# A change to a kernel

A Trainium2 kernel in raw Bass. Each change is traced through the code before it is run; then its result is given, and at the end why.

## The inputs

From the reference program:

~~~python
D_MODEL = 1024
BATCH = 1
SEQ = 512
DEPTH = 2
DEC_BATCH = 8
DEC_SEQ = 4
PAST_LEN = 512
PAGE_SIZE = 128
N_A_LAYERS = DEPTH // 2
N_B_LAYERS = DEPTH - N_A_LAYERS
CHUNK = 128
E_A = 2 * D_MODEL
N_GROUPS_A = 8
GROUP_A = E_A // N_GROUPS_A
N_HEADS = 16
HEAD_DIM = 64
E_B = N_HEADS * HEAD_DIM
Q_BLOCK = 128
PLE_DIM = 256
SB_BIAS_INIT = -7.0
EPS = 1e-6
kernel_name = "yoco_gmlp_stickbreaking_step"
_drawn_inputs = setup_inputs
def setup_inputs(seed: int = 0) -> dict:
    key = jax.random.key(seed)
    ks = jax.random.split(key, 24)
    f32 = jnp.float32
    n_pages = PAST_LEN // PAGE_SIZE
    n_used = DEC_BATCH * n_pages
    n_pool = n_used + n_used // 4
    nrm = lambda k, shape, s: (jax.random.normal(k, shape, f32) * s).astype(f32)
    page_table = jax.random.permutation(ks[4], n_pool)[:n_used].reshape(DEC_BATCH, n_pages).astype(jnp.int32)
    return {
        "x_prompt": nrm(ks[0], (BATCH, SEQ, D_MODEL), 1.0),
        "x_sample": nrm(ks[1], (DEC_BATCH, DEC_SEQ, D_MODEL), 1.0),
        "cache_k": nrm(ks[2], (n_pool, PAGE_SIZE, N_HEADS, HEAD_DIM), 1.0),
        "cache_v": nrm(ks[3], (n_pool, PAGE_SIZE, N_HEADS, HEAD_DIM), 1.0),
        "page_table": page_table,
        "p_prompt": nrm(ks[5], (DEPTH, BATCH, SEQ, PLE_DIM), 1.0),
        "p_sample": nrm(ks[6], (DEPTH, DEC_BATCH, DEC_SEQ, PLE_DIM), 1.0),
        "g_norm": 1.0 + nrm(ks[7], (DEPTH, D_MODEL), 0.02),
        "w_in_a": nrm(ks[8], (N_A_LAYERS, D_MODEL, 3 * E_A), D_MODEL ** -0.5),
        "ln_v_g": 1.0 + nrm(ks[9], (N_A_LAYERS, E_A), 0.02),
        "ln_v_b": nrm(ks[10], (N_A_LAYERS, E_A), 0.02),
        "w_spatial": nrm(ks[11], (N_A_LAYERS, N_GROUPS_A, CHUNK, CHUNK), CHUNK ** -0.5),
        "b_spatial": nrm(ks[12], (N_A_LAYERS, N_GROUPS_A, CHUNK), 0.02),
        "w_out_a": nrm(ks[13], (N_A_LAYERS, E_A, D_MODEL), 0.5 * E_A ** -0.5),
        "g_kv": 1.0 + nrm(ks[14], (D_MODEL,), 0.02),
        "w_kv": nrm(ks[15], (D_MODEL, 2 * E_B), D_MODEL ** -0.5),
        "w_in_b": nrm(ks[16], (N_B_LAYERS, D_MODEL, 2 * E_B), D_MODEL ** -0.5),
        "w_out_b": nrm(ks[17], (N_B_LAYERS, E_B, D_MODEL), E_B ** -0.5),
        "b_sb": SB_BIAS_INIT + nrm(ks[22], (N_B_LAYERS, N_HEADS), 0.1),
        "w_ple": nrm(ks[18], (DEPTH, PLE_DIM, D_MODEL), 0.5 * PLE_DIM ** -0.5),
        "g_ple": 1.0 + nrm(ks[19], (DEPTH, D_MODEL), 0.02),
        "w_ple_gate": nrm(ks[20], (DEPTH, D_MODEL, D_MODEL), D_MODEL ** -0.5),
        "g_final": 1.0 + nrm(ks[21], (D_MODEL,), 0.02),
    }
def setup_inputs(seed=0):
    import zlib
    import numpy as np
    out = dict(_drawn_inputs(seed))
    spreads = {}
    factors = {'cache_k': 24.12,
     'g_norm': 2.781,
     'ln_v_g': 7.79,
     'ln_v_b': 7.985,
     'b_spatial': 8.0,
     'g_kv': 8.229,
     'b_sb': 64.0,
     'g_ple': 64.0,
     'g_final': 7.525,
     'cache_v': 8.0,
     'w_in_b': 8.0,
     'w_out_b': 8.0}
    for name, (base, spread) in spreads.items():
        noise = np.random.default_rng([zlib.crc32(name.encode()), seed]).standard_normal(out[name].shape)
        drawn = base * np.exp(spread * noise) if base else spread * noise
        out[name] = __import__('jax').numpy.asarray(drawn.astype(out[name].dtype))
    for name, factor in factors.items():
        out[name] = (out[name] * factor).astype(out[name].dtype)
    return out
~~~

## The kernel

This version passes the check below. Parts that the changes do not touch are left out, as marked.

~~~python
from contextlib import ExitStack, contextmanager
import concourse.bass as bass
from concourse import mybir
F32 = mybir.dt.float32
F32R = mybir.dt.float32r
BF16 = mybir.dt.bfloat16
I32 = mybir.dt.int32
ACT = mybir.ActivationFunctionType
ALU = mybir.AluOpType
P = 128
SLOTS = 4
AHEAD = 3
EPS = 1e-6
FAR = -1e30
class Count:
    def __init__(self, start=0):
        self.before, self.here, self.reg, self.per = start, 0, None, 0
    def now(self, ahead=0):
        n = self.before + self.here + ahead
        return n if self.reg is None else self.reg * self.per + n
    def step(self, n=1):
        self.here += n
    def slot(self, ring, ahead=0):
        assert self.per % ring == 0
        return (self.before + self.here + ahead) % ring
    def lap(self, ring, ahead=0):
        assert self.per % ring == 0
        n = (self.before + self.here + ahead) // ring
        return n if self.reg is None else self.reg * (self.per // ring) + n
@contextmanager
def repeat(eng, turns, *counts):
    with eng.Fori(0, turns) as i:
        for c, per in counts:
            c.before, c.here, c.reg, c.per = c.before + c.here, 0, i, per
        yield i
        for c, per in counts:
            assert c.here == per, (c.here, per)
    for c, per in counts:
        c.before, c.here, c.reg, c.per = c.before + per * turns, 0, None, 0
def build(nc, x_prompt, x_sample, cache_k, cache_v, page_table, p_prompt, p_sample, g_norm, w_in_a, ln_v_g,
          ln_v_b, w_spatial, b_spatial, w_out_a, g_kv, w_kv, w_in_b, w_out_b, b_sb, w_ple, g_ple, w_ple_gate,
          g_final, y_prompt, y_sample, k_prompt, v_prompt, k_sample, v_sample, chunk_v_sample):
    D = g_kv.shape[0]
    TP = x_prompt.shape[1]
    NB, NQ = x_sample.shape[0], x_sample.shape[1]
    NS = NB * NQ
    T = TP + NS
    TH = T // 2
    KT = D // P
    E_A = ln_v_g.shape[1]
    NG = w_spatial.shape[1]
    NH = b_sb.shape[1]
    DH = D // NH
    NP = NH // 2
    QB = TP // P
    TT = QB + 1
    PLE = p_prompt.shape[3]
    PKT = PLE // P
    NPOOL = cache_k.shape[0]
# ... lines 60 to 65 stand in the diff
    w_out_a_v = w_out_a[0].rearrange("(hf kt p) n -> hf p kt n", p=P, hf=HALF)
    w_kv_v = w_kv.rearrange("(kt p) n -> p kt n", p=P)
    w_in_b_v = w_in_b[0].rearrange("(kt p) n -> p kt n", p=P)
# ... lines 69 to 76 left out
    ck_v = cache_k.rearrange("g t h d -> g t (h d)")
    cv_v = cache_v.rearrange("g t h d -> g t (h d)")
    N_AV = E_A // P
# ... lines 80 to 84 left out
    END_B = END_PL0 + 4 * NP
    END_BO = END_B + KT
    END = END_BO + N_PL
    with ExitStack() as ctx:
        def sem(name):
            return ctx.enter_context(nc.semaphore(name))
# ... lines 91 to 96 left out
        def place(name, shape, dt=F32, at=None):
            where = top[0] if at is None else at[0]
            t = nc.alloc_sbuf_tensor_at(name, shape, dt, offset=where)
            if at is None:
                top[0] += size(shape)
            else:
                at[0] += size(shape)
            return t
        ident = place("ident", [P, P])
        ones = place("ones", [P, P])
        negtri = place("negtri", [P, P])
        negones = place("negones", [P, P])
        rep = place("rep", [P, NB, NQ])
        blockdiag = place("blockdiag", [NS, NB, NQ])
        ident_b = place("ident_b", [P, P], BF16)
        unseen = place("unseen", [P, P], BF16)
        unseen_n = place("unseen_n", [NS, NH, NB, NQ], BF16)
# ... lines 114 to 119 stand in the diff
        ln_s = place("ln_s", [P, 4, TT])
        c0 = [0]
# ... lines 122 to 146 left out
        at = [x1_base]
# ... lines 148 to 154 left out
        at = [area]
# ... lines 156 to 167 left out
        at = [area]
        x_nat = place("x_nat", [P, TT, D], F32, at)
        at = [area]
# ... lines 171 to 178 left out
        at = [area]
# ... lines 180 to 187 left out
        absz = place("absz", [P, 2, TP], F32, at)
        relz = place("relz", [P, 2, TP], F32, at)
# ... lines 190 to 224 stand in the diff
        y_nat = place("y_nat", [P, TT, D], F32, at)
        ends.append(at[0])
        assert max(ends) <= nc.sbuf_usable_end, (max(ends), nc.sbuf_usable_end)
        sq_b = sq_a
        acc = [ctx.enter_context(nc.psum_tensor(f"acc{n}", [P, 2, 512], F32)) for n in range(2)]
        zb = [ctx.enter_context(nc.psum_tensor(f"zb{n}", [P, 512], F32)) for n in range(2)]
# ... lines 231 to 237 stand in the diff
            eng.wait_ge(semaphore, value)
        def rows(ap, n):
# ... lines 240 to 253 left out
        panel_done = sem("panel_done")
        turned = sem("turned")
        acc_read = sem("acc_read")
# ... lines 257 to 277 left out
        kv_out = [sem(f"kv_out{b}") for b in range(2)]
# ... lines 279 to 285 left out
        act_step = sem("act_step")
# ... lines 287 to 290 left out
        o_full = sem("o_full")
        o_read = sem("o_read")
# ... lines 293 to 301 stand in the diff
        softs_done = sem("softs_done")
        afters_done = sem("afters_done")
        ds_done = sem("ds_done")
        exps_done = sem("exps_done")
        os_full = sem("os_full")
        os_read = sem("os_read")
        y_scaled = sem("y_scaled")
        N_CONST = 18
        N_START = 1 + KT + 2
        ACC_UG = N_START + 2 * N_AV + 4
# ... lines 312 to 318 stand in the diff
            return slice(n, n + 1) if isinstance(n, int) else bass.ds(n, 1)
        def soft_at(kb):
            m = QB - 1 - kb
            return m * (m + 1) // 2 * P
        def bias_of(a, e):
            return bias[:, sl(a * 2 + e)]
        block = ctx.enter_context(nc.Block())
        @block.sync
        def _(sp):
            panel = Count()
            def load(src, view=None):
# ... lines 330 to 334 left out
                dst = raw[:, s, :, :]
                if view is not None:
                    dst = dst.rearrange("p (kt a) n -> p kt (a n)", kt=PKT)
                sp.dma_start(dst, src).then_inc(raw_in[s], 16)
# ... lines 339 to 343 left out
            for src, n in ((g_norm[0], KT), (g_norm[1], KT), (g_kv, KT), (g_ple[0], KT), (g_ple[1], KT),
                           (g_final, KT), (ln_v_g[0], E_A // P), (ln_v_b[0], E_A // P)):
                sp.dma_start(params[r:r + n, :], src.rearrange("(r c) -> r c", c=P)).then_inc(params_in, 16)
# ... lines 347 to 349 left out
            sp.dma_start(ws_nat[:, :, :], w_spatial[0].rearrange("g t s -> t g s")).then_inc(small_in, 16)
            sp.dma_start(bs_bc[:, :, 0:P], rows(b_spatial[0], P)).then_inc(small_in, 16)
# ... lines 352 to 357 stand in the diff
                    load(w_in_a_v[:, :, bass.ds(i * (SLOTS * P) + (E_A + (SLOTS + k) * P), P)])
            for hf in range(HALF):
                with repeat(sp, N_UG // SLOTS, (panel, SLOTS)) as i:
                    for k in range(SLOTS):
                        at0 = hf * D + (k // 2) * P + (k % 2) * 2 * E_A
                        load(w_in_a_v[:, :, bass.ds(i * (2 * P) + at0, P)])
                with repeat(sp, KT // SLOTS, (panel, SLOTS)) as i:
# ... lines 365 to 378 left out
            sp.wait_ge(vh_made, N_AV)
# ... lines 380 to 388 left out
            def store_pair(i, b):
                sp.wait_ge(acc_read, i * 6 + (ACC_B + 5 + 2))
                cs = bass.ds(i * P, P) if not isinstance(i, int) else slice(i * P, (i + 1) * P)
                sp.dma_start(kp_v[:, :, cs], k_nat[:, b, :, :]).then_inc(kv_out[b], 16)
                sp.dma_start(vp_v[:, :, cs], vb_nat[:, b, :, :]).then_inc(kv_out[b], 16)
            load_pair(0)
            load_pair(1)
            with repeat(sp, NP // 2 - 1, (panel, 8)) as m:
# ... lines 397 to 401 left out
            store_pair(NP - 2, 0)
            store_pair(NP - 1, 1)
# ... lines 404 to 430 stand in the diff
                sp.wait_ge(acc_read, ACC_Y + t + 1 + 2)
                if t < QB:
# ... lines 433 to 436 left out
            assert panel.now() == END
        @block.gpsimd
        def _(pool):
            panel, accs, sq_n, news, blk = Count(), Count(), Count(), Count(), Count()
            pool.memset(ident[:, :], 0.0).then_inc(const_set, 1)
            pool.memset(ones[:, :], 1.0).then_inc(const_set, 1)
            pool.memset(negones[:, :], -1.0).then_inc(const_set, 1)
            pool.memset(negtri[:, :], -1.0).then_inc(const_set, 1)
# ... lines 445 to 447 left out
            pool.memset(ws_ts[:, 0, 0, :], 0.0).then_inc(panel_done, SLOTS)
# ... lines 449 to 457 left out
            pool.affine_select(out=rep[:, :, :], in_=rep[:, :, :], compare_op=ALU.not_equal, fill=1.0, base=0,
                               pattern=[[0, NB], [-1, NQ]], channel_multiplier=1).then_inc(const_set, 1)
            pool.affine_select(out=blockdiag[:, :, :], in_=blockdiag[:, :, :], compare_op=ALU.is_ge, fill=0.0,
                               base=0, pattern=[[-NQ, NB], [0, NQ]], channel_multiplier=1).then_inc(const_set, 1)
# ... lines 462 to 549 left out
                def turn():
                    for k in range(2):
                        scale_next()
                        scale_next()
                        ytile.step()
                        pool.wait_ge(s_ready, ytile.now())
                        pool.tensor_tensor(u_r[:, :], u_r[:, :], s_t[:, :], ALU.mult).then_inc(us_done, 1)
                        pool.wait_ge(us_done, ytile.now())
                        pool.wait_ge(silu_done, ytile.now())
                        pool.tensor_tensor(s_t[:, :], u_r[:, :], g_r[:, :], ALU.mult).then_inc(y_made, 1)
# ... lines 560 to 593 left out
            pool.wait_ge(acc_read, ACC_S - 2 + 2)
            pool.memset(qbd[:, :, :, :], 0.0).then_inc(qbd_set, 1)
            pool.wait_ge(qbd_set, 1)
# ... lines 597 to 602 stand in the diff
                squares(n)
            embed()
        @block.scalar
        def _(act):
            panel, accs, news, roots = Count(), Count(), Count(), Count()
            def split_next():
                if panel.reg is None and panel.now() >= END:
# ... lines 610 to 612 left out
                act.wait_ge(panel_done, panel.now(1))
                nc.scalar.activation(w_hi[:, s, :, :], raw[:, s, :, :], ACT.Copy).then_inc(hi_made, 1)
                panel.step()
            def split_x(n, into, embedded=False):
# ... lines 617 to 622 left out
                nc.scalar.activation(act_hi[into][:, sl(n), :], h[:, sl(n), :], ACT.Copy).then_inc(x_hi, 1)
# ... lines 624 to 642 left out
            def mix_tile(j, jy):
                ytile.step()
                split_next()
                for t in range(TT):
                    n = P if t < QB else NS
                    ins = nc.scalar.activation(vhat[0:n, t, :], v_nat[0:n, t, bass.ds(j * P, P)], ACT.Identity,
# ... lines 649 to 696 left out
            def logs(n, a):
# ... lines 698 to 708 left out
                nc.scalar.activation(z, z, ACT.Ln, bias=1.0).then_inc(log_done, 1)
# ... lines 710 to 738 left out
            def out_hi(a):
                wait_apart(act, o_read, opair.now(2))
                nc.scalar.activation(act_hi[0][:, sl(a), 0:TP].rearrange("p a t -> p (a t)"), o_s[:, :], ACT.Copy)\
                    .then_inc(o_hi, 1)
            pair_step(0, 0, True, False, False)
            pair_step(1, 1, True, True, False)
            with repeat(act, NP // 2 - 1, (panel, 8), (blk, 4 * QB), (wblk, 4 * QB), (ah, 8 * QB), (accs, 12),
# ... lines 746 to 771 stand in the diff
                for k in range(SLOTS):
                    split_next()
# ... lines 774 to 777 left out
        def _(pe):
            panel, accs, blk = Count(), Count(), Count()
            def take_acc():
                pe.wait_ge(acc_read, accs.now(1))
                t = acc[accs.slot(2)]
                accs.step()
                return t
            def products(t, s, xh, xl, kts, start, stop):
                for kt in kts:
                    for wt, xt in ((w_hi, xh), (w_hi, xl), (w_lo, xh)):
                        for c in range(2):
                            mm = pe.matmul(t[:, c, 0:TH], wt[:, s, kt, :], xt[:, kt, c * TH:(c + 1) * TH],
# ... lines 790 to 792 left out
            def gemm(a):
# ... lines 794 to 796 left out
                products(t, s, act_hi[a], act_lo[a], range(KT), True, True).then_inc(panel_done, 1)
                panel.step()
            def turn_tokens(src):
# ... lines 800 to 802 left out
                pe.transpose(t[0:NS, 1, 0:P], src[:, TP:T], ident[:, :]).then_inc(turned, 1)
            def sum_squares():
                sums.step()
                pe.wait_ge(squared, sums.now() * KT)
                for c in range(2):
                    mm = pe.matmul(zb[c][:, 0:TH], ones[:, :], sumsq[:, c * TH:(c + 1) * TH], start=True, stop=True)
# ... lines 809 to 925 left out
            def values(n, par):
# ... lines 927 to 933 left out
                mm = pe.matmul(ob[par][r, kb * P:TP], vb_nat[:, par, kb, r], wts[:, n % 2, 0:w],
                               start=kb == QB - 1, stop=kb == 0, skip_group_check=True)
                if n == 2 * QB - 1:
                    mm.then_inc(o_full, 1)
            def pair_step(par, dense, att, prev):
                for n in range(2 * QB):
# ... lines 940 to 943 left out
                    if dense:
# ... lines 945 to 949 left out
                        mm = products(t, s, act_hi[1], act_lo[1], half, n % 2 == 0, n % 2 == 1)
                        if n % 2 == 1:
                            mm.then_inc(panel_done, 1)
# ... lines 953 to 959 left out
                if att and not dense:
                    after(2 * QB - 1)
                    values(2 * QB - 1, 1 - par)
            pair_step(0, True, False, False)
            pair_step(1, True, True, False)
            with repeat(pe, NP // 2 - 1, (panel, 8), (accs, 12), (blk, 4 * QB), (wblk, 4 * QB), (opair, 2)):
                pair_step(0, True, True, True)
# ... lines 967 to 1029 stand in the diff
                    gemm(0)
            embed(1, 1)
            sum_squares()
            pe.wait_ge(y_scaled, KT)
            for tt in range(TT):
                n = P if tt < QB else NS
                t = take_acc()
                for kt in range(KT):
                    mm = pe.transpose(t[0:n, kt // 4, (kt % 4) * P:(kt % 4 + 1) * P],
                                      y_t[:, kt, tt * P:tt * P + n], ident[:, :])
                mm.then_inc(turned, 1)
            assert panel.now() == END
        @block.vector
        def _(dve):
            panel, done, accs, turns, own, xt = Count(), Count(), Count(), Count(), Count(), Count()
# ... lines 1045 to 1052 left out
            def product():
                done.step()
                dve.wait_ge(panel_done, done.now(SLOTS))
# ... lines 1056 to 1058 left out
            def turn():
                turns.step()
                dve.wait_ge(turned, turns.now())
                t = acc[accs.slot(2)]
                accs.step()
                return t
            def lo_x(n, into, src=None):
                xt.step()
                dve.wait_ge(x_hi, xt.now())
                one = lambda x: x[:, sl(n), :].rearrange("p a t -> p (a t)")
# ... lines 1069 to 1074 left out
            def self_wait(ins):
                ins.then_inc(vec, 1)
                own.step()
                dve.wait_ge(vec, own.now())
# ... lines 1079 to 1266 left out
            def pair_step(i, par, dense, att, prev, stored):
                for n in range(2 * QB):
# ... lines 1269 to 1272 left out
                    if dense and n == 4:
                        if stored is not None:
                            dve.wait_ge(kv_out[par], stored)
# ... lines 1276 to 1292 left out
                    if dense and n == 5:
# ... lines 1294 to 1296 left out
                        dve.scalar_tensor_tensor(halves(qt_t[:, par, :]), both(t), SCALE, halves(rinv[:, :]),
                                                 ALU.mult, ALU.mult).then_inc(acc_read, 1)
                    if dense and n == 7:
                        t = product()
                        if att:
                            dve.wait_ge(sg_ready, i if isinstance(i, int) else i)
                        dve.tensor_tensor(halves(gb_r[:, :]), both(t), halves(rinv[:, :]), ALU.mult)\
                            .then_inc(acc_read, 1)
                if att and not dense:
                    out_pair(i - 1, 1 - par)
            pair_step(0, 0, True, False, False, None)
            pair_step(1, 1, True, True, False, None)
            with repeat(dve, NP // 2 - 1, (panel, 8), (done, 8), (accs, 12), (turns, 4), (blk, 4 * QB),
# ... lines 1310 to 1356 stand in the diff
            with repeat(dve, KT // SLOTS, (panel, SLOTS), (done, SLOTS), (accs, SLOTS), (xt, SLOTS)) as i:
                for k in range(SLOTS):
# ... lines 1359 to 1363 left out
            for n in range(KT):
                dve.scalar_tensor_tensor(y_t[:, n, :], h[:, n, :], g_final_c[:, n:n + 1], rinv[:, :], ALU.mult,
                                         ALU.mult).then_inc(y_scaled, 1)
# ... lines 1367 to 1375 left out
def kernel(**inputs):
# ... lines 1377 to 1389 left out
    outs = [xp, xs, tuple(xp[:2]) + heads, tuple(xp[:2]) + heads, tuple(xs[:2]) + heads, tuple(xs[:2]) + heads,
# ... lines 1391 to 1396 left out
~~~

## The check

Each version is built for the chip and then run in the instruction-level simulator with its race detector on. The run must end, and the outputs must be finite and agree with the reference within bounds. A version can fail by a data race, a semaphore race, a deadlock, NaN or inf, wrong values, a read of memory that it has not written, or a refusal by the build. The simulator fills memory that was never written with NaN and refuses most reads of bytes that still belong to an earlier tile.

## Change 1, to the kernel above

~~~diff
--- before.py
+++ after.py
@@ -60,6 +60,8 @@
     PAGES = page_table.shape[1]
     HALF = E_A // D
     SCALE = float(DH) ** -0.5
+    HQ = NH * NQ
+    QZ = HQ + 2 * NQ
     assert TH * 2 == T and TP == QB * P and D == KT * P and E_A == HALF * D and NP == KT
     assert g_norm.shape[0] == 2 and PAGES == QB and SCALE == 0.125 and NG == HALF * 4
     w_in_a_v = w_in_a[0].rearrange("(kt p) n -> p kt n", p=P)
@@ -114,6 +116,7 @@
         N_COL = 2 * KT + KT + 2 * KT + KT + 2 * (E_A // P)
         cols = place("cols", [P, N_COL])
         bias = place("bias", [P, NH])
+        bias_row = place("bias_row", [HQ, 1])
         pages = place("pages", [1, NB * PAGES], I32)
         bst = place("bst", [P, TT, N_AV // 4, 6])
         mv = place("mv", [P, TT, 2])
@@ -190,35 +193,40 @@
         wts = place("wts", [P, 2, TP], F32, at)
         o_s = place("o_s", [P, TP], F32, at)
         ats = [area]
-        ktb = place("ktb", [P, KT, PAGES * P], F32, ats)
+        kp_hi = place("kp_hi", [P, KT, PAGES * P], F32R, ats)
+        kp_lo = place("kp_lo", [P, KT, PAGES * P], F32R, ats)
         vpage1 = place("vpage1", [P, PAGES, D], F32, ats)
-        xs_b = place("xs_b", [P, PAGES, NH, NQ], F32, ats)
-        as_b = place("as_b", [P, PAGES, NH, NQ], F32, ats)
-        sp_b = place("sp_b", [P, PAGES, NH, NQ], F32, ats)
-        d_b = place("d_b", [P, PAGES, NH, NQ], F32, ats)
-        ws_b = place("ws_b", [P, PAGES, NH, NQ], F32, ats)
-        kpage1 = place("kpage1", [P, PAGES, D], F32, ats)
         at_s = [max(at[0], ats[0])]
         kts = place("kts", [P, NP, NS], F32, at_s)
         qts = place("qts", [P, NP, NS], F32, at_s)
+        qts_hi = place("qts_hi", [P, NP, NS], F32R, at_s)
+        qts_lo = place("qts_lo", [P, NP, NS], F32R, at_s)
         silu_s = place("silu_s", [P, NP, NS], F32, at_s)
         ks_nat = place("ks_nat", [NS, D], F32, at_s)
         vs_nat = place("vs_nat", [NS, D], F32, at_s)
         ends.append(at_s[0])
         ats = [at_s[0]]
+        sp_n = place("sp_n", [NS, NH, NS], F32, ats)
+        qz_hi = place("qz_hi", [P, NP * QZ], F32R, ats)
+        qz_lo = place("qz_lo", [P, NP * QZ], F32R, ats)
+        new = [ats[0]]
         qbd = place("qbd", [P, NP, 2, NS], F32, ats)
         xs_n = place("xs_n", [NS, NH, NS], F32, ats)
         as_n = place("as_n", [NS, NH, NS], F32, ats)
-        sp_n = place("sp_n", [NS, NH, NS], F32, ats)
         ws_n = place("ws_n", [NS, NH, NS], F32, ats)
-        os_s = place("os_s", [P, NP, NS], F32, ats)
-        bias_q = place("bias_q", [P, NH, NQ], F32, ats)
+        z_row = place("z_row", [HQ, PAGES * P], F32, new)
+        sp_b = place("sp_b", [P, PAGES, HQ], F32, new)
+        ws_b = place("ws_b", [P, PAGES, HQ], F32, new)
+        o_row = place("o_row", [HQ, D], F32, new)
+        assert new[0] <= ats[0] and PAGES * P == NH * NS
         ends.append(ats[0])
         at = [x1_base]
-        kpage0 = place("kpage0", [P, PAGES, D], F32, at)
+        kpage = place("kpage", [P, PAGES, D], F32, at)
         vpage0 = place("vpage0", [P, PAGES, D], F32, at)
+        os_s = place("os_s", [P, NP, NS], F32, at)
+        on_s = place("on_s", [P, NP, NS], F32, at)
         assert at[0] <= at_x1[0]
-        kpage, vpage = [kpage0, kpage1], [vpage0, vpage1]
+        vpage = [vpage0, vpage1]
         at = [x0_base]
         y_t = place("y_t", [P, KT, T], F32, at)
         at = [max(ends[1], area)]
@@ -231,7 +239,8 @@
         ob = [ctx.enter_context(nc.psum_tensor(f"ob{n}", [P, 512], F32)) for n in range(2)]
         def wait_apart(eng, semaphore, value):
             if isinstance(value, int):
-                eng.wait_ge(semaphore, value)
+                if value > 0:
+                    eng.wait_ge(semaphore, value)
                 return
             value = eng.to_reg(value)
             eng.wait_ge(const_set, N_CONST)
@@ -293,9 +302,18 @@
         sg_ready = sem("sg_ready")
         o_hi = sem("o_hi")
         o_lo = sem("o_lo")
-        page_in = [sem(f"page_in{n}") for n in range(2)]
+        k_in = sem("k_in")
+        v_in = [sem(f"v_in{n}") for n in range(2)]
+        bias_in = sem("bias_in")
+        q_split = sem("q_split")
+        qz_set = sem("qz_set")
+        kp_hi_made = sem("kp_hi_made")
+        zrow_full = sem("zrow_full")
+        zrow_read = sem("zrow_read")
+        os_sum = sem("os_sum")
         pages_in = sem("pages_in")
         qbd_set = sem("qbd_set")
+        qz_zeroed = sem("qz_zeroed")
         zs_full = sem("zs_full")
         xs_done = sem("xs_done")
         logs_done = sem("logs_done")
@@ -312,7 +330,9 @@
         ACC_PL0 = ACC_UG + HALF * (N_UG + KT)
         ACC_B = ACC_PL0 + PKT + 2 * KT
         ACC_S = ACC_B + 6 * NP
-        ACC_BO = ACC_S + NB * (KT // 2)
+        ACC_BO = ACC_S + NB * (KT // 2 + 1)
+        TURN_S = N_START + N_AV + 4 + PKT + 2 * 3 + 2 * NP
+        TURNS_B = KT // 2 + 1
         ACC_Y = ACC_BO + KT + PKT + 2 * KT
         ACC_END = ACC_Y + TT
         def sl(n):
@@ -352,6 +372,8 @@
             sp.dma_start(bias[:, :], rows(b_sb[0], P)).then_inc(small_in, 16)
             sp.dma_start(lng_bc[:, :], rows(ln_v_g[0], NS)).then_inc(small_in, 16)
             sp.dma_start(lnb_bc[:, :], rows(ln_v_b[0], NS)).then_inc(small_in, 16)
+            sp.dma_start(bias_row[:, :], b_sb[0].rearrange("(h a b) -> h a b", a=1, b=1).to_broadcast([NH, NQ, 1]))\
+                .then_inc(bias_in, 16)
             sp.dma_start(pages[:, :], page_table.rearrange("(a b) g -> a (b g)", a=1)).then_inc(pages_in, 16)
             with repeat(sp, N_AV // SLOTS - 1, (panel, SLOTS)) as i:
                 for k in range(SLOTS):
@@ -404,27 +426,35 @@
             sp.dma_start(k_sample.rearrange("b q h d -> (b q) (h d)"), ks_nat[:, :]).then_inc(out_done, 16)
             sp.dma_start(v_sample.rearrange("b q h d -> (b q) (h d)"), vs_nat[:, :]).then_inc(out_done, 16)
             sp.wait_ge(pages_in, 16)
+            def load_pages(k=None, v=None):
+                for b, dst, src, landed in ((k, kpage, ck_v, k_in), (v, v is not None and vpage[v[1]], cv_v,
+                                                                     v is not None and v_in[v[1]])):
+                    if b is None:
+                        continue
+                    b = b[0]
+                    for g in range(PAGES):
+                        one = pages[0:1, bass.ds(b * PAGES + g, 1)] if not isinstance(b, int) else \
+                            pages[0:1, b * PAGES + g:b * PAGES + g + 1]
+                        page = sp.value_load(one, min_val=0, max_val=NPOOL - 1)
+                        sp.dma_start(dst[:, g, :], src[bass.ds(page, 1), :, :].rearrange("a t d -> t (a d)"))\
+                            .then_inc(landed, 16)
+            sp.wait_ge(panel_done, END_B + SLOTS)
+            load_pages((0,), (0, 0))
+            sp.wait_ge(turned, TURN_S + KT // 2)
+            load_pages((1,))
             sp.wait_ge(o_lo, NP)
             sp.wait_ge(kv_out[0], 16 * NP)
             sp.wait_ge(kv_out[1], 16 * NP)
-            def load_pages(b, slot):
-                for g in range(PAGES):
-                    one = pages[0:1, bass.ds(b * PAGES + g, 1)] if not isinstance(b, int) else \
-                        pages[0:1, b * PAGES + g:b * PAGES + g + 1]
-                    page = sp.value_load(one, min_val=0, max_val=NPOOL - 1)
-                    sp.dma_start(kpage[slot][:, g, :], ck_v[bass.ds(page, 1), :, :].rearrange("a t d -> t (a d)"))\
-                        .then_inc(page_in[slot], 16)
-                    sp.dma_start(vpage[slot][:, g, :], cv_v[bass.ds(page, 1), :, :].rearrange("a t d -> t (a d)"))\
-                        .then_inc(page_in[slot], 16)
-            load_pages(0, 0)
-            load_pages(1, 1)
+            load_pages(None, (1, 1))
             with sp.Fori(0, NB // 2 - 1) as m:
                 for b in range(2):
-                    sp.wait_ge(os_full, m * 2 + (b + 1))
-                    load_pages(m * 2 + (2 + b), b)
+                    wait_apart(sp, turned, m * (2 * TURNS_B) + (TURN_S + TURNS_B * (b + 1) + KT // 2 - 1))
+                    load_pages((m * 2 + (2 + b),))
+                    wait_apart(sp, turned, m * (2 * TURNS_B) + (TURN_S + TURNS_B * (b + 1) + KT // 2))
+                    load_pages(None, (m * 2 + (2 + b), b))
             for n in range(AHEAD, KT):
                 load(w_out_b_v[:, :, n * P:(n + 1) * P])
-            sp.wait_ge(os_read, NB)
+            sp.wait_ge(o_lo, NP + 1)
             embed_inputs(1)
             embed_panels(1)
             for t in range(TT):
@@ -597,6 +627,24 @@
             for e in range(2):
                 r = slice(e * DH, (e + 1) * DH)
                 pool.tensor_copy(qbd[r, :, e, :], qts[r, :, :]).then_inc(qbd_set, 1)
+            pool.wait_ge(qbd_set, 3)
+            pool.memset(qz_hi[:, :].bitcast(F32), 0.0).then_inc(qz_zeroed, 1)
+            pool.wait_ge(qz_zeroed, 1)
+            pool.memset(qz_lo[:, :].bitcast(F32), 0.0).then_inc(qz_zeroed, 1)
+            pool.wait_ge(qz_zeroed, 2)
+            pool.wait_ge(q_split, 2)
+            def queries(b):
+                bq = slice(b * NQ, (b + 1) * NQ) if isinstance(b, int) else bass.ds(b * NQ, NQ)
+                for n, (dst, src) in enumerate(((qz_hi, qts_hi), (qz_lo, qts_lo))):
+                    wait_apart(pool, qz_set, b * 4 + 2 * n)
+                    for e in range(2):
+                        r = slice(e * DH, (e + 1) * DH)
+                        pool.tensor_copy(dst[r, :].rearrange("p (a n) -> p a n", n=QZ)[:, :, e * NQ:(e + 1) * NQ],
+                                         src[r, :, bq]).then_inc(qz_set, 1)
+            queries(0)
+            with pool.Fori(0, NB - 1) as m:
+                wait_apart(pool, zrow_full, m + 1)
+                queries(m + 1)
             accs.step(ACC_BO - ACC_PL0)
             for n in range(KT):
                 scale_next()
@@ -746,26 +794,55 @@
                         (opair, 2)) as m:
                 pair_step(m * 2 + 2, 0, True, True, True)
                 pair_step(m * 2 + 3, 1, True, True, True)
+            nc.scalar.activation(qts_hi[:, :, :], qts[:, :, :], ACT.Copy).then_inc(q_split, 1)
             pair_step(NP, 0, False, True, True)
             samp = Count()
-            def logs_s(src, dst):
-                samp.step()
-                act.wait_ge(xs_done, samp.now())
-                nc.scalar.activation(dst, src, ACT.Abs).then_inc(act_step, 1)
+            def logs_s(dst):
                 ah.step()
                 act.wait_ge(act_step, ah.now())
                 nc.scalar.activation(dst, dst, ACT.Exp, scale=-1.0).then_inc(act_step, 1)
                 ah.step()
                 act.wait_ge(act_step, ah.now())
                 nc.scalar.activation(dst, dst, ACT.Ln, bias=1.0).then_inc(logs_done, 1)
-            logs_s(xs_n[:, :, :], as_n[:, :, :])
+            tiles = Count(TURN_S)
+            def split_keys():
+                for two in range(KT // 2):
+                    tiles.step()
+                    wait_apart(act, turned, tiles.now())
+                    nc.scalar.activation(kp_hi[:, 2 * two:2 * two + 2, :], acc[tiles_acc.slot(2)][:, :, :], ACT.Copy)\
+                        .then_inc(kp_hi_made, 1)
+                    tiles_acc.step()
+            def weights_s(par):
+                samp.step()
+                wait_apart(act, afters_done, samp.now())
+                nc.scalar.activation(ws_b[:, :, :].rearrange("p g n -> p (g n)"), zb[par][:, 0:PAGES * HQ], ACT.Exp)\
+                    .then_inc(exps_done, 1)
+                tiles.step()
+                tiles_acc.step()
+            def step_s(par, more):
+                wait_apart(act, zs_full, samp.now(1))
+                nc.scalar.activation(sp_b[:, :, :].rearrange("p g n -> p (g n)"), zb[par][:, 0:PAGES * HQ], ACT.Abs)\
+                    .then_inc(act_step, 1)
+                logs_s(sp_b[:, :, :].rearrange("p g n -> p (g n)"))
+                if more:
+                    split_keys()
+                weights_s(par)
+            tiles_acc = Count(ACC_S)
+            act.wait_ge(xs_done, 1)
+            nc.scalar.activation(as_n[:, :, :], xs_n[:, :, :], ACT.Abs).then_inc(act_step, 1)
+            logs_s(as_n[:, :, :])
+            act.wait_ge(kv_out[0], 16 * NP)
+            act.wait_ge(kv_out[1], 16 * NP)
+            split_keys()
+            samp.step()
             act.wait_ge(ds_done, 1)
             nc.scalar.activation(ws_n[:, :, :], xs_n[:, :, :], ACT.Exp).then_inc(exps_done, 1)
-            with repeat(act, NB, (samp, 1), (ah, 2)):
-                logs_s(xs_b[:, :, :, :], as_b[:, :, :, :])
-                act.wait_ge(ds_done, samp.now())
-                nc.scalar.activation(ws_b[:, :, :, :], d_b[:, :, :, :], ACT.Exp).then_inc(exps_done, 1)
-            act.wait_ge(os_read, NB)
+            step_s(0, True)
+            with repeat(act, NB // 2 - 1, (samp, 2), (ah, 4), (tiles, 2 * TURNS_B), (tiles_acc, 2 * TURNS_B)):
+                step_s(1, True)
+                step_s(0, True)
+            step_s(1, False)
+            act.wait_ge(os_sum, 1)
             nc.scalar.activation(act_hi[0][:, :, TP:T], os_s[:, :, :], ACT.Copy).then_inc(o_hi, 1)
             accs.step(ACC_BO - ACC_S)
             with repeat(act, KT // SLOTS, (panel, SLOTS), (accs, SLOTS)) as i:
@@ -967,63 +1044,101 @@
                 pair_step(1, True, True, True)
             pe.wait_ge(acc_read, accs.now(2 - 1))
             pair_step(0, False, True, True)
+            kseq, lseq, seq, oseq = Count(), Count(), Count(), Count()
+            def keys():
+                pe.wait_ge(k_in, kseq.now() * (16 * PAGES) + 16 * PAGES)
+                kseq.step()
+                for two in range(KT // 2):
+                    t = take_acc()
+                    for m in range(2):
+                        for g in range(PAGES):
+                            mm = pe.transpose(t[:, m, g * P:(g + 1) * P],
+                                              kpage[:, g, (2 * two + m) * P:(2 * two + m + 1) * P], ident[:, :])
+                    mm.then_inc(turned, 1)
+            def logits_s():
+                pe.wait_ge(acc_read, accs.now(2))
+                pe.wait_ge(qz_set, lseq.now(1) * 4)
+                lseq.step()
+                for hp in range(NP):
+                    cs = slice(hp * HQ, (hp + 1) * HQ)
+                    for wt, xt in ((qz_hi, kp_hi), (qz_hi, kp_lo), (qz_lo, kp_hi)):
+                        mm = pe.matmul(ob[0][0:HQ, :], wt[:, cs], xt[:, hp, :],
+                                       start=hp == 0 and wt is qz_hi and xt is kp_hi, stop=hp == NP - 1 and wt is qz_lo)
+                mm.then_inc(zrow_full, 1)
+            def turn_logits(par):
+                pe.wait_ge(zrow_read, lseq.now())
+                for g in range(PAGES):
+                    mm = pe.matmul(zb[par][:, g * HQ:(g + 1) * HQ], z_row[:, g * P:(g + 1) * P], ident[0:HQ, 0:HQ],
+                                   start=g == 0, stop=False, skip_group_check=True)
+                mm.then_inc(zs_full, 1)
+            def after_s(par):
+                pe.wait_ge(softs_done, seq.now(2))
+                z = zb[par][:, 0:PAGES * HQ]
+                zv = z.rearrange("p (g n) -> p g n", g=PAGES)
+                bs = bass.ds(seq.now(), 1) if seq.reg is not None else slice(seq.now(), seq.now() + 1)
+                sn = sp_n[:, :, :].rearrange("p h (b q) -> p b h q", q=NQ)[:, bs, :, :]
+                for g in range(PAGES):
+                    pe.matmul(zv[:, g, :], negones[0:NS, :], sn, start=False, stop=False, skip_group_check=True)
+                for n in range(1, PAGES):
+                    pe.matmul(z[:, 0:(PAGES - n) * HQ], negones[:, :],
+                              sp_b[:, n:, :].rearrange("p g n -> p (g n)"), start=False, stop=False,
+                              skip_group_check=True)
+                pe.matmul(z, negtri[:, :], sp_b[:, :, :].rearrange("p g n -> p (g n)"), start=False, stop=True,
+                          skip_group_check=True).then_inc(afters_done, 1)
+            def values_s(par):
+                pe.wait_ge(exps_done, seq.now(2))
+                pe.wait_ge(v_in[par], seq.lap(2) * (16 * PAGES) + 16 * PAGES)
+                seq.step()
+                t = take_acc()
+                for c in range(2):
+                    for g in range(PAGES):
+                        mm = pe.matmul(t[0:HQ, c, :], ws_b[:, g, :], vpage[par][:, g, c * 512:(c + 1) * 512],
+                                       start=g == 0, stop=g == PAGES - 1)
+                mm.then_inc(turned, 1)
+            def turn_outputs():
+                pe.wait_ge(os_read, oseq.now(1))
+                oseq.step()
+                for hp in range(NP):
+                    mm = pe.matmul(ob[1][:, hp * 2 * NQ:(hp + 1) * 2 * NQ], o_row[:, hp * P:(hp + 1) * P],
+                                   ident[0:HQ, hp * 2 * NQ:(hp + 1) * 2 * NQ], start=hp == 0, stop=hp == NP - 1,
+                                   skip_group_check=True)
+                mm.then_inc(os_full, 1)
+            def step_s(par, outputs=True):
+                keys()
+                if outputs:
+                    turn_outputs()
+                after_s(par)
+                logits_s()
+                values_s(par)
+                turn_logits(1 - par)
             pe.wait_ge(qbd_set, 3)
             for hp in range(NP):
                 mm = pe.matmul(zb[0][0:NS, hp * 2 * NS:(hp + 1) * 2 * NS], kts[:, hp, :],
                                qbd[:, hp, :, :], start=hp == 0, stop=False, skip_group_check=True)
             pe.matmul(zb[0][0:NS, :], ident_b[0:NS, 0:NS], unseen_n[:, :, :, :], start=False, stop=False,
                       skip_group_check=True).then_inc(zs_full, 1)
+            keys()
             pe.wait_ge(softs_done, 1)
             pe.matmul(zb[0][0:NS, :], negtri[0:NS, 0:NS], sp_n[:, :, :], start=False, stop=True,
                       skip_group_check=True).then_inc(afters_done, 1)
+            pe.wait_ge(o_lo, NP)
+            logits_s()
             pe.wait_ge(exps_done, 1)
-            seq = Count()
-            def sequence(b, par, lap):
-                pe.wait_ge(page_in[par], lap * (32 * PAGES) + 32 * PAGES)
-                for two in range(KT // 2):
-                    t = take_acc()
-                    for m in range(2):
-                        for g in range(PAGES):
-                            mm = pe.transpose(t[:, m, g * P:(g + 1) * P],
-                                              kpage[par][:, g, (2 * two + m) * P:(2 * two + m + 1) * P], ident[:, :])
-                    mm.then_inc(turned, 1)
-                pe.wait_ge(acc_read, accs.now(2))
-                q = qbd[:, :, :, :].rearrange("p a e (b q) -> p a e b q", q=NQ)
-                sn = sp_n[:, :, :].rearrange("p h (b q) -> p h b q", q=NQ)
-                wn = ws_n[:, :, :].rearrange("p h (b q) -> p h b q", q=NQ)
-                zv = zb[par][:, 0:PAGES * NH * NQ].rearrange("p (g h q) -> p g h q", g=PAGES, q=NQ)
-                bs = bass.ds(b, 1)
-                seq.step()
-                for g in range(PAGES):
-                    for hp in range(NP):
-                        mm = pe.matmul(zv[:, g, 2 * hp:2 * hp + 2, :], ktb[:, hp, g * P:(g + 1) * P],
-                                       q[:, hp, :, bs, :].rearrange("p e b q -> p e (b q)"),
-                                       start=g == 0 and hp == 0, stop=False, skip_group_check=True)
-                mm.then_inc(zs_full, 1)
-                pe.wait_ge(softs_done, seq.now(1))
-                for g in range(PAGES):
-                    pe.matmul(zv[:, g, :, :], negones[0:NS, :], sn[:, :, bs, :].rearrange("p h b q -> p h (b q)"),
-                              start=False, stop=False, skip_group_check=True)
-                    for later in range(g + 1, PAGES):
-                        pe.matmul(zv[:, g, :, :], negones[:, :], sp_b[:, later, :, :], start=False, stop=False,
-                                  skip_group_check=True)
-                    mm = pe.matmul(zv[:, g, :, :], negtri[:, :], sp_b[:, g, :, :], start=False,
-                                   stop=g == PAGES - 1, skip_group_check=True)
-                mm.then_inc(afters_done, 1)
-                pe.wait_ge(exps_done, seq.now(1))
-                ov = ob[par][:, 0:NH * NQ].rearrange("p (h q) -> p h q", q=NQ)
-                for hp in range(NP):
-                    hs = slice(2 * hp, 2 * hp + 2)
-                    pe.matmul(ov[:, hs, :], vs_nat[:, hp * P:(hp + 1) * P],
-                              wn[:, hs, bs, :].rearrange("p h b q -> p h (b q)"), start=hp == 0, stop=False,
-                              skip_group_check=True)
-                    for g in range(PAGES):
-                        mm = pe.matmul(ov[:, hs, :], vpage[par][:, g, hp * P:(hp + 1) * P], ws_b[:, g, hs, :],
-                                       start=False, stop=hp == NP - 1 and g == PAGES - 1, skip_group_check=True)
-                mm.then_inc(os_full, 1)
-            with repeat(pe, NB // 2, (accs, KT), (seq, 2)) as m:
-                for par in range(2):
-                    sequence(m * 2 + par, par, m)
+            for hp in range(NP):
+                mm = pe.matmul(ob[1][:, hp * 2 * NS:(hp + 1) * 2 * NS], vs_nat[:, hp * P:(hp + 1) * P],
+                               ws_n[:, 2 * hp:2 * hp + 2, :], start=hp == 0, stop=hp == NP - 1,
+                               skip_group_check=True)
+            mm.then_inc(os_full, 1)
+            turn_logits(0)
+            step_s(0, False)
+            with repeat(pe, NB // 2 - 1, (accs, 2 * TURNS_B), (kseq, 2), (lseq, 2), (seq, 2), (oseq, 2)):
+                step_s(1)
+                step_s(0)
+            turn_outputs()
+            after_s(1)
+            values_s(1)
+            pe.wait_ge(acc_read, accs.now(2))
+            turn_outputs()
             pe.wait_ge(o_lo, NP + 1)
             with repeat(pe, KT // SLOTS, (panel, SLOTS), (accs, SLOTS)):
                 for k in range(SLOTS):
@@ -1310,47 +1425,80 @@
                         (opair, 2)) as m:
                 pair_step(m * 2 + 2, 0, True, True, True, m * 32 + 32)
                 pair_step(m * 2 + 3, 1, True, True, True, m * 32 + 32)
+            dve.wait_ge(q_split, 1)
+            dve.tensor_tensor(qts_lo[:, :, :], qts[:, :, :], qts_hi[:, :, :].bitcast(F32), ALU.subtract)\
+                .then_inc(q_split, 1)
             pair_step(NP, 0, False, True, True, None)
-            def soft_s(n, z, x, lg, sp, bc):
-                dve.wait_ge(zs_full, n)
-                dve.tensor_tensor(x, z, bc, ALU.add).then_inc(xs_done, 1)
-                dve.wait_ge(xs_done, n)
-                dve.wait_ge(logs_done, n)
-                dve.scalar_tensor_tensor(sp, x, 0.0, lg, ALU.max, ALU.add).then_inc(softs_done, 1)
+            samp, kseq = Count(), Count()
+            def split_keys():
+                for two in range(KT // 2):
+                    kseq.step()
+                    dve.wait_ge(kp_hi_made, kseq.now())
+                    t = turn()
+                    dve.tensor_tensor(kp_lo[:, 2 * two:2 * two + 2, :], t[:, :, :],
+                                      kp_hi[:, 2 * two:2 * two + 2, :].bitcast(F32), ALU.subtract)\
+                        .then_inc(acc_read, 1)
+            def logits_out():
+                zrow.step()
+                dve.wait_ge(zrow_full, zrow.now())
+                dve.tensor_scalar(z_row[:, :], ob[0][0:HQ, :], bias_row[:, 0:1], None, ALU.add).then_inc(zrow_read, 1)
+            def outputs(b):
+                outs.step()
+                dve.wait_ge(os_full, outs.now())
+                bq = bass.ds(b * NQ, NQ) if not isinstance(b, int) else slice(b * NQ, (b + 1) * NQ)
+                for e in range(2):
+                    r = slice(e * DH, (e + 1) * DH)
+                    ov = ob[1][r, 0:HQ].rearrange("p (a e q) -> p a e q", e=2, q=NQ)[:, :, e, :]
+                    ins = dve.tensor_tensor(os_s[r, :, bq], ov, on_s[r, :, bq], ALU.add)
+                ins.then_inc(os_read, 1)
+            def step_s(par, more, before=None):
+                samp.step()
+                dve.wait_ge(logs_done, samp.now())
+                dve.scalar_tensor_tensor(sp_b[:, :, :].rearrange("p g n -> p (g n)"), zb[par][:, 0:PAGES * HQ], 0.0,
+                                         sp_b[:, :, :].rearrange("p g n -> p (g n)"), ALU.max, ALU.add)\
+                    .then_inc(softs_done, 1)
+                if more:
+                    split_keys()
+                if before is not None:
+                    outputs(before)
+                if more:
+                    logits_out()
+                t = turn()
+                dve.tensor_copy(o_row[:, :].rearrange("p (c n) -> p c n", c=2), t[0:HQ, :, :]).then_inc(acc_read, 1)
+            zrow, outs = Count(), Count()
             z = zb[0][0:NS, :].rearrange("p (h t) -> p h t", t=NS)
             bc = bias[0:NS, :][:, :, None].to_broadcast([NS, NH, NS])
-            soft_s(1, z, xs_n[:, :, :], as_n[:, :, :], sp_n[:, :, :], bc)
+            samp.step()
+            dve.wait_ge(zs_full, 1)
+            dve.tensor_tensor(xs_n[:, :, :], z, bc, ALU.add).then_inc(xs_done, 1)
+            dve.wait_ge(xs_done, 1)
+            dve.wait_ge(logs_done, 1)
+            dve.scalar_tensor_tensor(sp_n[:, :, :], xs_n[:, :, :], 0.0, as_n[:, :, :], ALU.max, ALU.add)\
+                .then_inc(softs_done, 1)
+            dve.wait_ge(kv_out[0], 16 * NP)
+            dve.wait_ge(kv_out[1], 16 * NP)
+            split_keys()
             dve.wait_ge(afters_done, 1)
             dve.tensor_tensor(xs_n[:, :, :], z, bc, ALU.add).then_inc(ds_done, 1)
-            samp = Count(1)
-            self_wait(dve.tensor_copy(bias_q[:, :, :], bias[:, :][:, :, None].to_broadcast([P, NH, NQ])))
-            with repeat(dve, NB // 2, (turns, KT), (accs, KT), (samp, 2)) as m:
-                for par in range(2):
-                    samp.step()
-                    for two in range(KT // 2):
-                        t = turn()
-                        dve.tensor_copy(ktb[:, 2 * two:2 * two + 2, :], t[:, :, :]).then_inc(acc_read, 1)
-                    z = zb[par][:, 0:PAGES * NH * NQ].rearrange("p (g n) -> p g n", g=PAGES)
-                    flat = lambda x: x[:, :, :, :].rearrange("p g h q -> p g (h q)")
-                    bc = bias_q[:, :, :].rearrange("p h q -> p (h q)")[:, None, :].to_broadcast([P, PAGES, NH * NQ])
-                    dve.wait_ge(zs_full, samp.now())
-                    dve.tensor_tensor(flat(xs_b), z, bc, ALU.add).then_inc(xs_done, 1)
-                    dve.wait_ge(xs_done, samp.now())
-                    dve.wait_ge(logs_done, samp.now())
-                    dve.scalar_tensor_tensor(sp_b[:, :, :, :].rearrange("p g h q -> p (g h q)"),
-                                             xs_b[:, :, :, :].rearrange("p g h q -> p (g h q)"), 0.0,
-                                             as_b[:, :, :, :].rearrange("p g h q -> p (g h q)"), ALU.max, ALU.add)\
-                        .then_inc(softs_done, 1)
-                    dve.wait_ge(afters_done, samp.now())
-                    dve.tensor_tensor(flat(d_b), z, bc, ALU.add).then_inc(ds_done, 1)
-                    dve.wait_ge(os_full, samp.now(-1))
-                    bq = bass.ds(m * (2 * NQ) + par * NQ, NQ)
-                    for e in range(2):
-                        r = slice(e * DH, (e + 1) * DH)
-                        ov = ob[par][r, 0:NH * NQ].rearrange("p (a e q) -> p a e q", e=2, q=NQ)[:, :, e, :]
-                        ins = dve.tensor_tensor(os_s[r, :, bq], ov, silu_s[r, :, bq], ALU.mult)
-                    ins.then_inc(os_read, 1)
-            dve.wait_ge(os_read, NB)
+            dve.wait_ge(bias_in, 16)
+            logits_out()
+            outs.step()
+            dve.wait_ge(os_full, 1)
+            for e in range(2):
+                r = slice(e * DH, (e + 1) * DH)
+                ins = dve.tensor_copy(on_s[r, :, :], ob[1][r, :].rearrange("p (a e n) -> p a e n", e=2, n=NS)[:, :, e, :])
+            ins.then_inc(os_read, 1)
+            dve.wait_ge(os_read, 1)
+            step_s(0, True)
+            with repeat(dve, NB // 2 - 1, (turns, 2 * TURNS_B), (accs, 2 * TURNS_B), (samp, 2), (kseq, KT),
+                        (zrow, 2), (outs, 2)) as m:
+                step_s(1, True, m * 2)
+                step_s(0, True, m * 2 + 1)
+            step_s(1, False, NB - 2)
+            outputs(NB - 1)
+            dve.wait_ge(os_read, NB + 1)
+            dve.tensor_tensor(os_s[:, :, :], os_s[:, :, :], silu_s[:, :, :], ALU.mult).then_inc(os_sum, 1)
+            dve.wait_ge(os_sum, 1)
             dve.wait_ge(o_hi, NP + 1)
             dve.tensor_tensor(act_lo[0][:, :, TP:T], os_s[:, :, :], act_hi[0][:, :, TP:T].bitcast(F32),
                               ALU.subtract).then_inc(o_lo, 1)
~~~

### Trace

1. The diff, hunk by hunk.
 - Constants: HQ=64, QZ=72.
 - SBUF: `bias_row`; `kp_hi`/`kp_lo` replace `ktb`; `qts_hi/lo`, `qz_hi/lo`; `z_row`, `sp_b`, `ws_b`, `o_row` laid over `qbd`, `xs_n`, `as_n`, `ws_n`; one `kpage`; `os_s` moved to the x1 region, and a new `on_s` there.
 - `wait_apart` skips integer zero waits.
 - Semaphores: `k_in`, `v_in`, `bias_in`, `q_split`, `qz_set`, `kp_hi_made`, `zrow_full/read`, `os_sum`, `qz_zeroed`.
 - Counts: ACC_BO = ACC_S+40, TURN_S, TURNS_B=5.
 - sp: bias load, and page loads keyed on `turned`.
 - Pool: qz memsets and per-sequence `queries`.
 - ACT: query and key splitting, Abs/Exp/Ln in `sp_b`, Exp from `zb` into `ws_b`.
 - PE: `keys`, `logits_s` (ob[0]), `turn_logits` (zb), `after_s`, `values_s` (acc), `turn_outputs` (ob[1]).
 - DVE: `split_keys`, `logits_out`, `outputs`, and the `o_row` copy.

2. Overlay bytes. Old side: `qbd`, `xs_n`, `as_n`, `ws_n` are 2048 each, 8192 in all. New side: `z_row` 2048, `sp_b` 1024, `ws_b` 1024, `o_row` 4096, also 8192, so the assert holds. In x1, 16384+16384+1024+1024 = 34816 bytes. The bound `at_x1[0]` is left out, but an act hi/lo pair of 8*544*4 each is also 34816.

3. Overlay lifetimes.
 - `z_row` over `qbd`: DVE waits `zrow_full`, and PE issues `logits_s(0)` after the matmuls that read `qbd`. TensorE matmuls complete in program order, as the Trainium skill's TensorE page states.
 - `sp_b` over `xs_n`: ACT waits zs_full 2, and PE gives that after exps_done 1, the last `xs_n` read.
 - `o_row` over `as_n`/`ws_n`: its first write waits for the turned count of values(0), after the `ws_n` matmuls.
 These close.

4. Does the zero-padded query window pick the right columns? Block hp is written at hp*72+e*4+q, which is hp*64+(8hp+4e+q). For hp=0 that is columns 0..7 and for hp=7 it is 56..63 of window 448..511. In window 7 the previous block ends at 439, below 448. Rows are therefore h*4+q, and `bias_row` repeats each head NQ times to match. Its destination is [64,1] and its source [16,4,1], 64 elements each. Whether the builder accepts unequal ranks is not shown; this remains a small risk, as does the F32 memset of memory later read as F32R.

5. `queries(b)` overwrites qz. For b=1 Pool waits zrow_full 1, so `logits_s(0)` has finished. PE waits qz_set 4*(b+1). Writes to one tensor cover disjoint halves, and each pair is chained by `qz_set`. Closed. `qts_hi` is read from `qts` before `pair_step(NP...)`; the ACT waits that would order it behind DVE's write are in omitted lines, so nothing is concluded there.

6. Page loads. Turned counts past TURN_S: keys(0) ends at 4, keys(1) at 8, values(0) at 9, keys(2) at 13, values(1) at 14. At m=0,b=0, sp waits +8 and then loads k(2), and +9 and then v(2). At b=1 it waits +13 and +14. At m=2,b=1 the waits are 20+13=33 and 34, for k(7) and v(7); keys(6) ends at 33 and values(5) at 34. Each refill follows the last read. `seq.lap(2)` gives 0,0,1,1,...,3,3, matching `v_in`. The absolute TURN_S depends on omitted turned increments.

7. PSUM chains. `turn_logits` sets start only at g=0 and the rest overwrite cleared bits. zb[1-par] was last read by the ACT Exp of the sequence before, covered by the exps_done wait in `values_s`. In `after_s` the shift n subtracts page g+n from page g, and negtri covers all four pages, equal to the removed loops. ACT waits afters_done samp.now(), which is 2 for b=0 and matches. The bias is already in z, so Exp straight from zb is right.

8. `o_row` handoff in the loop. PE's writer side is `values_s(b)` into acc; DVE does `turn()` then `dve.tensor_copy(o_row...)` with acc_read. The reader `turn_outputs` waits only on `pe.wait_ge(os_read, oseq.now(1))`. What proves that `o_row` holds V(b-1)? In `step_s(b)`, `keys()` runs first. If V(b-1) is acc tile v, keys take v+1..v+4, and the take of v+4 waits for the read of v+2. DVE copies acc v earlier in its queue, so this orders the `o_row` write. It holds for b=1 and b=6, because `keys()` is present.

9. The tail. The first `step_s(0, False)` is b=0, and the loop of NB//2-1=3 trips does b=1..6, calling `turn_outputs` for outputs 0..5. Sequence 6 ends with `values_s(0)` and then `turn_logits(1)`. The next PE lines are
 `turn_outputs()` / `after_s(1)` / `values_s(1)`.
 This `turn_outputs` reads V(6), with no `keys()` before it and no acc_read wait. Which waits could stand in?
 - `os_read`: oseq is 6, so it waits for 7. The increments are 1 from `on_s` plus outputs(0)..(5), which is 7. `outputs(5)` runs in DVE's `step_s(0, True, m*2+1)` at m=2, before that step's `turn()` and `o_row` copy.
 - `zrow_read` in `turn_logits`: the wait is lseq=8. DVE's `logits_out()` for sequence 7 is also before the V(6) `turn()` and copy.
 - `acc_read`: the last wait that includes V data is in `logits_s(7)`, issued before `values_s(6)`. The take in `values_s(6)` concerns a keys tile.
 - `softs_done` for sequence 7 would cover it, but it stands in `after_s(1)`, after the read.
 None covers the copy.

10. Concretely, values(6) raises `turned`; DVE then copies 2x512 columns from PSUM into `o_row`. Meanwhile PE needs only four short transposes before its `o_row` reads, since both semaphores it waits on are already satisfied or will be without the copy. The write of V(6) and the read of V(6) have no ordering edge on any schedule. The tail's final `turn_outputs()` does have `pe.wait_ge(acc_read, accs.now(2))` before it, so V(7) is safe and only V(6) is not.

11. Remaining places. `ob[1]` reuse is guarded by `os_read`. Is DVE's next overwrite of `o_row` guarded? `outputs(6)` waits os_full before V(7) is copied. `os_sum` waits os_read 9, equal to 1+8. No cycle appears: PE can always proceed at the tail, which is exactly the lack of a wait.

12. Ranking. The unordered `o_row` pair between DVE's V(6) copy and PE's first tail `turn_outputs()` is present on every schedule. A stale read would also give sequence 6 the values of sequence 5, but the race detector should meet the pair first. The builder risks in step 4 are only possible. The forecast is a data race on `o_row`.

Verdict before the run: it fails with a data race (chance of passing: 6 in 100).

### Result

The version failed with a data race.

~~~text
RaceCondition: Single-core race (core 0)
WRITE(o_row_132) without proper synchronization with prior op READ(o_row_132) which is PE instruction #6408, but this WRITE is only synchronized with PE instructions through #6403.
Prior Instruction I-6524 :  PE Matmult wait:S[os_read]>=7 out=[dt.float32@ob1_set:[[512, 128], [1, 8]]] in=[dt.float32@ident_49_set:[[128, 64], [1, 8]], dt.float32@o_row_132_set:[[1024, 64], [1, 128]]] start_tensor_calc=True stop_tensor_calc=False tile_size=(64, 128) tile_position=(0, 0) 
Current Instruction I-8744 : DVE TensorCopy wait:S[turned]>=R[DVE_tmp_8741] out=[dt.float32@o_row_132_set:[[1024, 64], [1, 1024]]] in=[dt.float32@acc1_set:[[1024, 64], [1, 1024]]]  update:S[acc_read]++1
~~~

## Trying a fix

Step 9 found it. The prior READ is PE Matmult I-6524 in the first tail `turn_outputs()`, waiting `os_read>=7`; the current WRITE is DVE TensorCopy I-8744, sequence 6's `o_row` copy from acc1. PE must first wait for that copy's `acc_read`.

~~~diff
--- before.py
+++ after.py
@@ -1135,4 +1135,5 @@
                 step_s(1)
                 step_s(0)
+            pe.wait_ge(acc_read, accs.now(2))
             turn_outputs()
             after_s(1)
~~~

`accs.now(2)` counts every tile taken, the values tile of sequence 6 included, as before the last `turn_outputs()`. DVE reaches that copy with `os_full`, `zrow_full` and `turned` already raised by PE, so no cycle forms. Counts and space stay unchanged. The next `acc_read` increment follows `values_s(1)`, after the wait, so no semaphore race arises. The remaining risk is a hidden fault in the tail, the last embed or the float32r numbers. Chance of passing: 85 in 100.

The patched version passed the check.

The run confirms the missing edge: the one added wait lets the check pass, though the patched version was not run on a chip. It cures the fault, because the awaited `acc_read` is raised by the copy itself. It takes away no permitted overlap. The four matmuls of `turn_logits(1)` stand before the wait, the eight of `turn_outputs()` all read `o_row`, and `after_s(1)` already waits for `softs_done` 9, which DVE raises after the copy. By the printed lines, calling `turn_outputs()` after `after_s(1)` would also order the pair (not run).

## Why change 1 failed

A reader on another engine is ordered behind a compute instruction's write by a wait that the write's own increment satisfies, or one that a later compute instruction or a drain of the writer's engine satisfies, or a chain of waits through other engines that starts from such an increment. In the loop `keys()` gives that, since its `take_acc()` calls wait for `acc_read` counts past the copy's. Before the change there was no `o_row`: DVE read the outputs from `ob[par]` after `os_full`.

A chip could be harmed: the Trainium skill's architecture page calls engines independent processors and unsynced access to the same memory a real hazard. PE could transpose sequence 5's row or a mixture (not run).

The trace in hindsight. The forecast was right. Step 9 decided it and holds: it ran the three loop trips to sequence 6 and tested `os_read`, `zrow_read`, `acc_read` and `softs_done` against DVE's order. Step 8, which also holds, named the protection inside the loop. Steps 2, 5 and 6 rested partly on left-out lines (the x1 bound, the write of `qts`, the base behind TURN_S), and step 4 left open the bias load's ranks and the F32 memset. The patched version keeps those lines and passes, so the result settles them for this check.

To carry over. When a pipelined loop is unrolled into a tail that drops a stage, recheck each handoff that this stage's waits ordered. Here the dropped `keys()` carried the `acc_read` waits that protected `o_row`.
